# A change to a kernel

A Trainium2 kernel in Tile for eight cores. Each change is traced through the code before it is run; then its result is given, and at the end why.

## The inputs

From the reference program:

~~~python
D_MODEL = 2048
BATCH = 1
SEQ = 512
DEPTH = 1
CHUNK = 64
Q_BLOCK = 128
HEAD_DIM = 128
N_FOX_HEADS = D_MODEL // (2 * HEAD_DIM)
N_RET_HEADS = D_MODEL // (2 * HEAD_DIM)
D_FOX = N_FOX_HEADS * HEAD_DIM
D_RET = N_RET_HEADS * HEAD_DIM
D_MIX = D_FOX + D_RET
D_IN = 3 * D_FOX + N_FOX_HEADS + 4 * D_RET
N_GROUPS = 4
EXPERTS_PER_GROUP = 8
N_EXPERTS = N_GROUPS * EXPERTS_PER_GROUP
TOP_K = 2
D_EXPERT = D_MODEL // 4
MOE_BLOCK = 128
ROPE_BASE = 10000.0
EPS = 1e-6
FORGET_BIAS_INIT = 3.0
kernel_name = "hybrid_fox_retention_hmoe_adaln"
_drawn_inputs = setup_float32
def setup_float32(seed: int = 0) -> dict:
    key = jax.random.key(0)
    ks = jax.random.split(key, 20)
    L, D = DEPTH, D_MODEL
    nrm = jax.random.normal
    return {
        "x": nrm(ks[0], (BATCH, SEQ, D), jnp.float32),
        "c": nrm(ks[1], (BATCH, D), jnp.float32),
        "w_ada": nrm(ks[2], (L, D, 6 * D), jnp.float32) * D ** -0.5,
        "b_ada": 0.02 * nrm(ks[3], (L, 6 * D), jnp.float32),
        "norm1_w": 1.0 + 0.01 * nrm(ks[4], (L, D), jnp.float32),
        "w_in": nrm(ks[5], (L, D, D_IN), jnp.float32) * D ** -0.5,
        "forget_bias": FORGET_BIAS_INIT + 0.1 * nrm(ks[6], (L, N_FOX_HEADS), jnp.float32),
        "q_norm_w": 1.0 + 0.01 * nrm(ks[7], (L, HEAD_DIM), jnp.float32),
        "k_norm_w": 1.0 + 0.01 * nrm(ks[8], (L, HEAD_DIM), jnp.float32),
        "ret_norm_w": 1.0 + 0.01 * nrm(ks[9], (L, D_RET), jnp.float32),
        "w_out": nrm(ks[10], (L, D_MIX, D), jnp.float32) * D_MIX ** -0.5,
        "norm2_w": 1.0 + 0.01 * nrm(ks[11], (L, D), jnp.float32),
        "w_coarse": nrm(ks[12], (L, D, N_GROUPS), jnp.float32) * D ** -0.5,
        "b_coarse": 0.01 * nrm(ks[13], (L, N_GROUPS), jnp.float32),
        "w_fine": nrm(ks[14], (L, N_GROUPS, D, EXPERTS_PER_GROUP), jnp.float32) * D ** -0.5,
        "b_fine": 0.01 * nrm(ks[15], (L, N_GROUPS, EXPERTS_PER_GROUP), jnp.float32),
        "w1": nrm(ks[16], (L, N_EXPERTS, D, D_EXPERT), jnp.float32) * D ** -0.5,
        "w3": nrm(ks[17], (L, N_EXPERTS, D, D_EXPERT), jnp.float32) * D ** -0.5,
        "w2": nrm(ks[18], (L, N_EXPERTS, D_EXPERT, D), jnp.float32) * D_EXPERT ** -0.5,
    }
def setup_float32(seed=0):
    import zlib
    import numpy as np
    out = dict(_drawn_inputs(seed))
    spreads = {}
    factors = {'norm1_w': 4.779,
     'forget_bias': 2.883,
     'q_norm_w': 5.334,
     'k_norm_w': 4.419,
     'ret_norm_w': 3.284,
     'norm2_w': 2.886,
     'b_coarse': 3.705,
     'b_fine': 6.961}
    for name, (base, spread) in spreads.items():
        noise = np.random.default_rng([zlib.crc32(name.encode()), seed]).standard_normal(out[name].shape)
        drawn = base * np.exp(spread * noise) if base else spread * noise
        out[name] = __import__('jax').numpy.asarray(drawn.astype(out[name].dtype))
    for name, factor in factors.items():
        out[name] = (out[name] * factor).astype(out[name].dtype)
    return out
def setup_inputs():
    return {k: jnp.asarray(v).astype(jnp.bfloat16) for k, v in setup_float32(0).items()}
~~~

## The kernel

This version passes the check below.

~~~python
import numpy as np
import ml_dtypes
from contextlib import ExitStack
import concourse.bass as bass
import concourse.tile as tile
from concourse import mybir
from concourse.kernels.custom_comms.mesh import tile_mesh_allgather_device, tile_mesh_alltoall_device
F32 = mybir.dt.float32
BF = mybir.dt.bfloat16
F16 = mybir.dt.float16
AF = mybir.ActivationFunctionType
OP = mybir.AluOpType
AX = mybir.AxisListType
EPS = 1e-6
NEG = -1.0e30
GROUPS = [list(range(8))]
def input_shard_spec():
    return {}
def _consts():
    p = np.arange(128)
    c = {}
    k = np.arange(512)
    c["identb"] = np.eye(128, dtype=ml_dtypes.bfloat16)
    c["pack"] = np.concatenate([
        np.where(p[None, :] > p[:, None], NEG, 0.0),
        (p[:, None] < p[None, :]).astype(np.float32),
        np.broadcast_to(p[None, :], (128, 128)),
        -(k[None, :] >= p[:, None]).astype(np.float32)], 1).astype(ml_dtypes.bfloat16)
    pos = np.arange(512, dtype=np.float32)
    theta = (np.float32(10000.0) ** (-np.arange(64, dtype=np.float32) / np.float32(64))).astype(np.float32)
    ang = (pos[:, None] * theta[None, :]).astype(np.float32)
    cs = np.stack([np.cos(ang), np.sin(ang)], 1).astype(np.float32)
    c["cs"] = cs.reshape(4, 128, 2, 64).transpose(1, 0, 2, 3).copy()
    lg = np.log(1.0 - 2.0 ** (-5.0 - np.arange(8)))
    d = k[None, :] - p[:, None]
    dt = np.where(d >= 0, np.exp(lg[:, None, None] * np.maximum(d, 0)) * 128.0 ** -0.5, 0.0)
    c["dt"] = dt.astype(np.float32)
    return c
def kernel(tc, ins, outs):
    nc = tc.nc
    out = outs[0]
    V, S, G, T, SY = nc.vector, nc.scalar, nc.gpsimd, nc.tensor, nc.sync
    pid = nc.partition_id()
    ds = bass.ds
    C = _consts()
    dc = {n: nc.inline_tensor(a, name="k_" + n) for n, a in C.items()}
    K = 1024
    es = ExitStack()
    with es:
        keep = es.enter_context(tc.tile_pool(name="keep", bufs=1))
        big = es.enter_context(tc.tile_pool(name="big", bufs=1))
        tmp = es.enter_context(tc.tile_pool(name="tmp", bufs=2))
        ps = es.enter_context(tc.tile_pool(name="ps", bufs=8, space=bass.MemoryType.PSUM))
        def PS(shape, dt=F32):
            return ps.tile(shape, dt, name="psb", tag="b")
        def A(name, shape, dt, off):
            return big.tile(shape, dt, name=name, bufs=1, offset=int(off * K))
        def T2(name, shape, dt=F32):
            return tmp.tile(shape, dt, name=name, tag="t2", bufs=4)
        def rsqrt(o, i, n):
            m = tmp.tile([128, 4], F32, name="rs_m", bufs=2)[:, 0:o.shape[1]]
            y = tmp.tile([128, 4], F32, name="rs_y", bufs=2)[:, 0:o.shape[1]]
            u = tmp.tile([128, 4], F32, name="rs_u", bufs=2)[:, 0:o.shape[1]]
            V.tensor_scalar(m, i, 1.0 / n, EPS, OP.mult, OP.add)
            yi = y.bitcast(mybir.dt.int32)
            V.tensor_scalar(yi, m.bitcast(mybir.dt.int32), 1, None, OP.logical_shift_right)
            V.tensor_scalar(yi, yi, -1.0, float(0x5F3759DF), OP.mult, OP.add)
            for it in range(3):
                V.tensor_tensor(u, y, y, OP.mult)
                V.scalar_tensor_tensor(u, u, -0.5, m, OP.mult, OP.mult)
                V.scalar_tensor_tensor(o if it == 2 else y, u, 1.5, y, OP.add, OP.mult)
        vt = keep.tile([128, 128], BF, name="vt")
        V.memset(vt[:], 0.0)
        xn = A("xn", [128, 4, 2048], BF, 0)
        x_src = ins["x"][0].rearrange("(t p) d -> p t d", p=128)
        for t in range(4):
            S.dma_start(xn[:, t, :], x_src[:, t, :])
        ct = keep.tile([128, 16], BF, name="ct")
        G.dma_start(ct[:], ins["c"][0].rearrange("(p k) -> p k", p=128))
        ident = keep.tile([128, 128], BF, name="ident")
        SY.dma_start(ident[:], dc["identb"][:, :])
        SY.dma_start(vt[0:16, :], ins["norm1_w"][0].rearrange("(k p) -> k p", p=128))
        SY.dma_start(vt[16:32, :], ins["norm2_w"][0].rearrange("(k p) -> k p", p=128))
        ba = ins["b_ada"][0].rearrange("(j c) -> j c", j=6)[:, ds(pid * 256, 256)]
        G.dma_start(vt[32:44, :], ba.rearrange("j (h p) -> j h p", p=128))
        G.dma_start(vt[46:47, :], ins["q_norm_w"][:, :])
        G.dma_start(vt[47:48, :], ins["k_norm_w"][:, :])
        G.dma_start(vt[48:49, :], ins["ret_norm_w"][:, ds(pid * 128, 128)])
        fb = keep.tile([128, 1], BF, name="fb")
        G.dma_start(fb[:], ins["forget_bias"][0][ds(pid, 1)].partition_broadcast(128))
        wa_src = ins["w_ada"][0].rearrange("(p k) c -> p k c", k=16)
        wa = {}
        def load_ada(j, off):
            wa[j] = A("wa%d" % j, [128, 16, 256], BF, off)
            SY.dma_start(wa[j][:], wa_src[:, :, ds(pid * 256 + j * 2048, 256)])
        load_ada(1, 96)
        load_ada(0, 104)
        win = [A("win%d" % i, [128, 16, 128], BF, 64 + 4 * i) for i in range(7)]
        wf = keep.tile([128, 16, 8], BF, name="wf")
        pack = keep.tile([128, 896], BF, name="pack")
        maskn, tri, iota = pack[:, 0:128], pack[:, 128:256], pack[:, 256:384]
        cst = A("cst", [128, 4, 2, 64], F32, 136)
        dtab = A("dtab", [128, 512], F32, 140)
        win_src = ins["w_in"][0].rearrange("(k p) c -> p k c", p=128)
        segs = dict(qa=0, ka=1024, va=2048, qb=3080, kb=4104, vb=5128, gb=6152)
        order = ["qa", "ka", "va", "qb", "kb", "vb", "gb"]
        for i, sname in enumerate(order):
            SY.dma_start(win[i][:], win_src[:, :, ds(pid * 128 + segs[sname], 128)])
            if i == 1:
                SY.dma_start(wf[:], win_src[:, :, 3072:3080])
                SY.dma_start(pack[:], dc["pack"][:, :])
            if i == 2:
                SY.dma_start(cst[:], dc["cs"][:, :, :, :])
            if i == 4:
                SY.dma_start(dtab[:], dc["dt"][:, :, :][ds(pid, 1)].rearrange("o p q -> (o p) q"))
        wrb = keep.tile([128, 2, 36], BF, name="wrb")
        brow = keep.tile([128, 36], BF, name="brow")
        load_ada(4, 48)
        SY.dma_start(wrb[:, :, 0:4], ins["w_coarse"][0][ds(pid * 256, 256), :].rearrange("(h p) e -> p h e", p=128))
        load_ada(3, 56)
        for h in range(2):
            SY.dma_start(wrb[:, h, 4:36].rearrange("p (g e) -> p g e", g=4),
                         ins["w_fine"][0][:, ds(pid * 256 + h * 128, 128), :].rearrange("g p e -> p g e"))
        SY.dma_start(brow[:, 0:4], ins["b_coarse"][0].partition_broadcast(128))
        SY.dma_start(brow[:, 4:36], ins["b_fine"][0].rearrange("g e -> (g e)").partition_broadcast(128))
        load_ada(2, 112)
        load_ada(5, 120)
        wout = A("wout", [128, 16, 256], BF, 128)
        wo_src = ins["w_out"][0].rearrange("(k p) c -> p k c", p=128)
        SY.dma_start(wout[:], wo_src[:, :, ds(pid * 256, 256)])
        ones = keep.tile([128, 128], BF, name="ones")
        V.memset(ones[:], 1.0)
        onef = keep.tile([128, 1], F32, name="onef")
        V.memset(onef[:], 1.0)
        wts = []
        SLOT = [96, 16, 32, 64, 48, 80, 0]
        for e in range(4):
            for nm in ("w1", "w3", "w2"):
                i = len(wts)
                rows = 16 if nm != "w2" else 4
                cols = 512 if nm != "w2" else 2048
                w = A("x%d" % i, [128, rows, cols], BF, SLOT[i % 7])
                wts.append(w)
        def load_w(i):
            e, nm = i // 3, ("w1", "w3", "w2")[i % 3]
            w = wts[i]
            src = ins[nm][0][ds(pid * 4 + e, 1)].rearrange("o (k p) f -> p (o k) f", p=128)
            r = 8 if nm != "w2" else 2
            for q in range(2):
                SY.dma_start(w[:, q * r:(q + 1) * r, :], src[:, q * r:(q + 1) * r, :])
        pv = PS([128, 128], BF)
        T.transpose(pv[:], vt[:], ident[:])
        vec = keep.tile([128, 64], F32, name="vec")
        V.tensor_copy(vec[:], pv[:, 0:64])
        ce = keep.tile([128, 16], F32, name="ce")
        S.activation(ce[:], ct[:], AF.Exp, scale=-1.0)
        V.tensor_scalar(ce[:], ce[:], 1.0, None, OP.add)
        V.reciprocal(ce[:], ce[:])
        V.tensor_tensor(ce[:], ce[:], ct[:], OP.mult)
        chl = keep.tile([128, 16, 2], BF, name="chl")
        V.tensor_copy(chl[:, :, 0], ce[:])
        V.tensor_tensor(chl[:, :, 1], ce[:], chl[:, :, 0], OP.subtract)
        i16 = keep.tile([128, 128], F16, name="i16")
        V.tensor_copy(i16[:], ident[:])
        identf = keep.tile([128, 128], F32, name="identf")
        V.tensor_copy(identf[:], ident[:])
        mods = keep.tile([128, 6, 2], F32, name="mods")
        m2 = keep.tile([128, 6, 2], F32, name="m2")
        def ada(js):
            pm = PS([128, 6, 2, 2])
            for a, j in enumerate(js):
                for h in range(2):
                    for k in range(16):
                        T.matmul(pm[:, a, h, :], wa[j][:, k, h * 128:(h + 1) * 128], chl[:, k, :],
                                 start=(k == 0), stop=(k == 15))
            for a, j in enumerate(js):
                V.tensor_reduce(m2[:, j, :], pm[:, a, :, :], AX.X, OP.add)
                V.tensor_tensor(mods[:, j, :], m2[:, j, :], vec[:, 32 + 2 * j:34 + 2 * j], OP.add)
        ssq = keep.tile([128, 4], F32, name="ssq")
        rstd = keep.tile([128, 4], F32, name="rstd")
        junk = A("junk", [128, 2048], BF, 144)
        xh = A("xh", [128, 4, 2048], F16, 16)
        hT = A("hT", [128, 16, 512], F16, 32)
        for t in range(4):
            S.activation(junk[:], xn[:, t, :], AF.Square, accum_out=ssq[:, t:t + 1])
            rsqrt(rstd[:, t:t + 1], ssq[:, t:t + 1], 2048.0)
            V.tensor_scalar(xh[:, t, :], xn[:, t, :], rstd[:, t:t + 1], None, OP.mult)
            for k8 in range(2):
                px = PS([128, 8, 128], F16)
                for k in range(8):
                    kk = k8 * 8 + k
                    T.transpose(px[:, k, :], xh[:, t, kk * 128:(kk + 1) * 128], i16[:])
                (V.tensor_copy if k8 else S.copy)(hT[:, k8 * 8:k8 * 8 + 8, t * 128:(t + 1) * 128], px[:])
        xo = A("xo", [128, 4, 256], BF, 160)
        V.tensor_copy(xo[:], xn[:, :, ds(pid * 256, 256)])
        xoT = keep.tile([128, 2, 512], BF, name="xoT")
        for h in range(2):
            px = PS([128, 512], BF)
            for t in range(4):
                T.transpose(px[:, t * 128:(t + 1) * 128], xo[:, t, h * 128:(h + 1) * 128], ident[:])
            S.copy(xoT[:, h, :], px[:])
        ada([1, 0])
        ev1 = keep.tile([128, 8, 4], F32, name="ev1")
        snd1 = keep.tile([128, 4], F32, name="snd1")
        V.tensor_copy(snd1[:], mods[:, 0:2, :].rearrange("p j h -> p (j h)"))
        tile_mesh_allgather_device(tc, ev1[:], snd1[:], "R p f -> S p R f", replica_groups=GROUPS)
        a1 = keep.tile([128, 8, 2], F32, name="a1")
        V.scalar_tensor_tensor(a1[:], ev1[:, :, 2:4], 1.0, vec[:, 0:16].rearrange("p (r h) -> p r h", h=2), OP.add, OP.mult)
        h1 = A("h1", [128, 16, 512], F16, 0)
        for k in range(16):
            if k % 3 == 2:
                S.activation(h1[:, k, :], hT[:, k, :], AF.Identity, scale=a1[:, k // 2, k % 2:k % 2 + 1],
                             bias=ev1[:, k // 2, k % 2:k % 2 + 1])
            else:
                V.tensor_scalar(h1[:, k, :], hT[:, k, :], a1[:, k // 2, k % 2:k % 2 + 1],
                                ev1[:, k // 2, k % 2:k % 2 + 1], OP.mult, OP.add)
        va = keep.tile([128, 4, 128], F16, name="va")
        vb = keep.tile([128, 4, 128], F16, name="vb")
        wsg = keep.tile([128, 4, 128], F32, name="wsg")
        fz = keep.tile([128, 4], F32, name="fz")
        qT = keep.tile([128, 512], F16, name="qT")
        kT = keep.tile([128, 512], F16, name="kT")
        qbT = keep.tile([128, 512], F16, name="qbT")
        kbT = keep.tile([128, 512], F16, name="kbT")
        wqk = keep.tile([128, 1], F32, name="wqk")
        V.scalar_tensor_tensor(wqk[:], vec[:, 46:47], 128.0 ** -0.5, vec[:, 47:48], OP.mult, OP.mult)
        def seg(w, n=128):
            z = PS([128, 4, n])
            for t in range(4):
                for k in range(16):
                    T.matmul(z[:, t, :], h1[:, k, t * 128:(t + 1) * 128], w[:, k, 0:n], start=(k == 0), stop=(k == 15))
            return z
        def flipT(nat, dst, scale=None, eng="s"):
            pt = PS([128, 512])
            for t in range(4):
                T.transpose(pt[:, t * 128:(t + 1) * 128], nat[:, t, :], identf[:])
            if scale is not None:
                S.activation(dst, pt[:], AF.Copy, scale=scale)
            elif eng == "s":
                S.copy(dst, pt[:])
            else:
                V.tensor_copy(dst, pt[:])
        def normed(z, sname):
            sq = T2("sq_" + sname, [128, 4, 128])
            S.activation(sq[:], z[:], AF.Square)
            ss = tmp.tile([128, 4], F32, name="ss")
            V.tensor_reduce(ss[:], sq[:], AX.X, OP.add)
            rsqrt(ss[:], ss[:], 128.0)
            nat = T2("nat_" + sname, [128, 4, 128])
            V.tensor_tensor(nat[:], z[:], ss[:].unsqueeze(2).to_broadcast([128, 4, 128]), OP.mult)
            return nat
        def rope(z, dst):
            co = cst[:, :, 0, :].unsqueeze(2).to_broadcast([128, 4, 2, 64])
            si = cst[:, :, 1, :].unsqueeze(2).to_broadcast([128, 4, 2, 64])
            zz = z[:].rearrange("p t (h c) -> p t h c", h=2)
            r1 = T2("r1", [128, 4, 2, 64])
            r2 = T2("r2", [128, 4, 2, 64])
            V.tensor_tensor(r1[:], zz, co, OP.mult)
            V.tensor_tensor(r2[:], zz, si, OP.mult)
            nat = T2("natr", [128, 4, 128])
            V.tensor_tensor(nat[:, :, 0:64], r1[:, :, 0, :], r2[:, :, 1, :], OP.subtract)
            V.tensor_tensor(nat[:, :, 64:128], r1[:, :, 1, :], r2[:, :, 0, :], OP.add)
            flipT(nat, dst, eng="s")
        zq = seg(win[0])
        flipT(normed(zq, "q"), qT[:], scale=wqk[:])
        zk = seg(win[1])
        flipT(normed(zk, "k"), kT[:])
        zf = seg(wf, 8)
        V.tensor_copy(fz[:], zf[:, :, ds(pid, 1)].rearrange("p t o -> p (t o)"))
        zv = seg(win[2])
        S.copy(va[:], zv[:])
        fbf = keep.tile([128, 1], F32, name="fbf")
        V.tensor_copy(fbf[:], fb[:])
        V.tensor_scalar(fz[:], fz[:], fbf[:], None, OP.add)
        na = keep.tile([128, 4], F32, name="na")
        V.scalar_tensor_tensor(na[:], fz[:], -1.0, fz[:], OP.mult, OP.min)
        S.activation(na[:], na[:], AF.Exp)
        S.activation(na[:], na[:], AF.Ln, bias=1.0)
        lf = keep.tile([128, 4], F32, name="lf")
        V.scalar_tensor_tensor(lf[:], fz[:], 0.0, na[:], OP.min, OP.subtract)
        nu = A("nu", [128, 512], F32, 138)
        V.tensor_copy(nu[:], pack[:, 384:896])
        lfb = T2("lfb", [128, 4, 128])
        V.tensor_copy(lfb[:], lf[:].unsqueeze(2).to_broadcast([128, 4, 128]))
        pc = PS([128, 512])
        for j in range(4):
            T.matmul(pc[:, j * 128:512], lfb[:, j, :], nu[:, 0:512 - 128 * j], start=(j == 0), stop=(j == 3),
                     skip_group_check=True)
        ncB = A("ncB", [128, 512], F32, 142)
        V.tensor_copy(ncB[:], pc[:])
        mineF = keep.tile([128, 512], F16, name="mineF")
        mineR = keep.tile([128, 512], F16, name="mineR")
        for t in range(4):
            n = (t + 1) * 128
            sp = PS([128, 512])
            T.matmul(sp[:, 0:n], qT[:, t * 128:n], kT[:, 0:n], start=True, stop=False, skip_group_check=True)
            T.matmul(sp[:, t * 128:n], ident[:], maskn, start=False, stop=True, skip_group_check=True)
            s2 = T2("s2", [128, 512])
            V.tensor_tensor(s2[:, 0:n], sp[:, 0:n], ncB[:, 0:n], OP.add)
            mx = tmp.tile([128, 1], F32, name="mx")
            V.tensor_reduce(mx[:], s2[:, 0:n], AX.X, OP.max, negate=True)
            ph = tmp.tile([128, 512], F16, name="ph", tag="t1", bufs=4)
            l = tmp.tile([128, 1], F32, name="l")
            S.activation(ph[:, 0:n], s2[:, 0:n], AF.Exp, bias=mx[:], accum_out=l[:])
            V.reciprocal(l[:], l[:])
            V.tensor_scalar(ph[:, 0:n], ph[:, 0:n], l[:], None, OP.mult)
            pp = PS([128, 4, 128], F16)
            for k in range(t + 1):
                T.transpose(pp[:, k, :], ph[:, k * 128:(k + 1) * 128], i16[:])
            pTt = tmp.tile([128, 4, 128], F16, name="pTt", tag="t1", bufs=4)
            S.copy(pTt[:, 0:t + 1, :], pp[:, 0:t + 1, :])
            po = PS([128, 128])
            for k in range(t + 1):
                T.matmul(po[:], va[:, k, :], pTt[:, k, :], start=(k == 0), stop=(k == t))
            V.tensor_copy(mineF[:, t * 128:n], po[:])
        rope(seg(win[3]), qbT[:])
        rope(seg(win[4]), kbT[:])
        PTr = A("PTr", [128, 4, 512], F16, 160)
        for k in range(4):
            st = PS([128, 512])
            n = 512 - 128 * k
            T.matmul(st[:, 0:n], kbT[:, k * 128:(k + 1) * 128], qbT[:, k * 128:512], start=True, stop=True)
            V.tensor_tensor(PTr[:, k, k * 128:512], st[:, 0:n], dtab[:, 0:n], OP.mult)
        zvb = seg(win[5])
        S.copy(vb[:], zvb[:])
        evF = A("evF", [128, 8, 512], F16, 144)
        tile_mesh_allgather_device(tc, evF[:], mineF[:], "R p f -> S p R f", replica_groups=GROUPS)
        zg = seg(win[6])
        eg = T2("eg", [128, 4, 128])
        S.activation(eg[:], zg[:], AF.Exp, scale=-1.0)
        V.tensor_scalar(eg[:], eg[:], 1.0, None, OP.add)
        V.reciprocal(eg[:], eg[:])
        V.tensor_tensor(wsg[:], zg[:], eg[:], OP.mult)
        po = PS([128, 4, 128])
        for t in range(4):
            for k in range(t + 1):
                T.matmul(po[:, t, :], PTr[:, k, t * 128:(t + 1) * 128], vb[:, k, :], start=(k == 0), stop=(k == t))
        onat = normed(po, "o")
        ob = T2("ob", [128, 4, 128])
        V.tensor_tensor(ob[:], onat[:], wsg[:], OP.mult)
        flipT(ob, mineR[:], scale=vec[:, 48:49])
        evR = A("evR", [128, 8, 512], F16, 152)
        tile_mesh_allgather_device(tc, evR[:], mineR[:], "R p f -> S p R f", replica_groups=GROUPS)
        ada([4, 3])
        ada([2, 5])
        a2o = keep.tile([128, 2], F32, name="a2o")
        V.scalar_tensor_tensor(a2o[:], mods[:, 4, :], 1.0, vec[:, ds(pid * 2 + 16, 2)], OP.add, OP.mult)
        wrp = keep.tile([128, 2, 36], F32, name="wrp")
        wrf = keep.tile([128, 2, 36], F32, name="wrf")
        sh2b = tmp.tile([128, 2, 128], F32, name="sh2b", tag="t1", bufs=4)
        g2b_ = tmp.tile([128, 2, 128], F32, name="g2b_", tag="t1", bufs=4)
        for h in range(2):
            V.tensor_scalar(wrp[:, h, :], wrb[:, h, :], a2o[:, h:h + 1], None, OP.mult)
            V.tensor_copy(wrf[:, h, :], wrb[:, h, :])
            V.tensor_copy(sh2b[:, h, :], mods[:, 3, h:h + 1].to_broadcast([128, 128]))
            V.tensor_copy(g2b_[:, h, :], mods[:, 5, h:h + 1].to_broadcast([128, 128]))
        pg = PS([128, 300])
        for h in range(2):
            T.matmul(pg[:, h * 128:(h + 1) * 128], g2b_[:, h, :], identf[:], start=True, stop=True)
        for h in range(2):
            T.matmul(pg[:, 256:292], sh2b[:, h, :], wrf[:, h, :], start=(h == 0), stop=(h == 1))
        g2B = keep.tile([128, 256], F32, name="g2B")
        S.copy(g2B[:], pg[:, 0:256])
        ev2 = keep.tile([128, 8, 40], F32, name="ev2")
        snd2 = keep.tile([128, 40], F32, name="snd2")
        V.tensor_copy(snd2[:, 0:4], mods[:, 3:5, :].rearrange("p j h -> p (j h)"))
        V.tensor_copy(snd2[:, 4:40], pg[:, 256:292])
        tile_mesh_allgather_device(tc, ev2[:], snd2[:], "R p f -> S p R f", replica_groups=GROUPS)
        a2 = keep.tile([128, 8, 2], F32, name="a2")
        V.scalar_tensor_tensor(a2[:], ev2[:, :, 2:4], 1.0, vec[:, 16:32].rearrange("p (r h) -> p r h", h=2), OP.add, OP.mult)
        bias = keep.tile([128, 36], F32, name="bias")
        V.tensor_reduce(bias[:], ev2[:, :, 4:40].rearrange("p r f -> p f r"), AX.X, OP.add)
        V.tensor_tensor(bias[:], bias[:], brow[:], OP.add)
        for i in range(7):
            load_w(i)
        x1T = A("x1T", [128, 2, 512], F32, 112)
        sqT = A("sqT", [128, 2, 512], F32, 116)
        x1b = A("x1b", [128, 2, 512], BF, 120)
        x1s = A("x1s", [128, 4, 256], BF, 122)
        x1n = A("x1n", [128, 4, 256], F32, 124)
        pms = [PS([128, 512]) for _ in range(2)]
        for i, (ev, base) in enumerate(((evF, 0), (evR, 8))):
            for h in range(2):
                for r in range(8):
                    T.matmul(pms[h][:], wout[:, base + r, h * 128:(h + 1) * 128], ev[:, r, :],
                             start=(i == 0 and r == 0), stop=(i == 1 and r == 7))
        for h in range(2):
            V.scalar_tensor_tensor(x1T[:, h, :], pms[h][:], mods[:, 2, h:h + 1], xoT[:, h, :], OP.mult, OP.add)
            S.activation(sqT[:, h, :], x1T[:, h, :], AF.Square)
            V.tensor_copy(x1b[:, h, :], x1T[:, h, :])
        snd3 = keep.tile([128, 148], F32, name="snd3")
        pl = PS([128, 4, 37])
        for t in range(4):
            for h in range(2):
                T.matmul(pl[:, t, 0:36], x1T[:, h, t * 128:(t + 1) * 128], wrp[:, h, :], start=(h == 0), stop=(h == 1))
            for h in range(2):
                T.matmul(pl[:, t, 36:37], sqT[:, h, t * 128:(t + 1) * 128], onef[:], start=(h == 0), stop=(h == 1))
        V.tensor_copy(snd3[:], pl[:].rearrange("p a b -> p (a b)"))
        ev3 = A("ev3", [128, 8, 148], F32, 128)
        tile_mesh_allgather_device(tc, ev3[:], snd3[:], "R p f -> S p R f", replica_groups=GROUPS)
        pxb = PS([128, 4, 256], BF)
        for t in range(4):
            for h in range(2):
                T.transpose(pxb[:, t, h * 128:(h + 1) * 128], x1b[:, h, t * 128:(t + 1) * 128], ident[:])
        S.copy(x1s[:], pxb[:])
        xall = A("xall", [128, 8, 1024], BF, 144)
        tile_mesh_allgather_device(tc, xall[:], x1s[:].rearrange("p t c -> p (t c)"), "R p f -> S p R f", replica_groups=GROUPS)
        for half in range(2):
            pxf = PS([128, 2, 256])
            for t2 in range(2):
                for h in range(2):
                    T.transpose(pxf[:, t2, h * 128:(h + 1) * 128],
                                x1T[:, h, (half * 2 + t2) * 128:(half * 2 + t2 + 1) * 128], identf[:])
            S.copy(x1n[:, half * 2:half * 2 + 2, :], pxf[:])
        lsum = keep.tile([128, 148], F32, name="lsum")
        V.tensor_reduce(lsum[:], ev3[:].rearrange("p r f -> p f r"), AX.X, OP.add)
        l4 = lsum[:].rearrange("p (t f) -> p t f", t=4)
        rs2 = keep.tile([128, 4], F32, name="rs2")
        rsqrt(rs2[:], l4[:, :, 36], 2048.0)
        lg = keep.tile([128, 4, 36], F32, name="lg")
        for t in range(4):
            V.scalar_tensor_tensor(lg[:, t, :], l4[:, t, 0:36], rs2[:, t:t + 1], bias[:], OP.mult, OP.add)
        cm = keep.tile([128, 4], F32, name="cm")
        V.tensor_reduce(cm[:], lg[:, :, 0:4], AX.X, OP.max)
        dcx = keep.tile([128, 4, 4], F32, name="dcx")
        V.tensor_tensor(dcx[:], lg[:, :, 0:4], cm[:].unsqueeze(2).to_broadcast([128, 4, 4]), OP.subtract)
        ecx = keep.tile([128, 4, 4], F32, name="ecx")
        S.activation(ecx[:], dcx[:], AF.Exp)
        pgr = keep.tile([128, 4], F32, name="pgr")
        gneg = keep.tile([128, 4, 4], F32, name="gneg")
        V.tensor_scalar(gneg[:], dcx[:], 0.0, NEG, OP.is_lt, OP.mult)
        fm = keep.tile([128, 4, 32], F32, name="fm")
        V.tensor_tensor(fm[:].rearrange("p t (g e) -> p t g e", g=4), lg[:, :, 4:36].rearrange("p t (g e) -> p t g e", g=4),
                        gneg[:].unsqueeze(3).to_broadcast([128, 4, 4, 8]), OP.add)
        t1 = keep.tile([128, 4], F32, name="t1")
        V.tensor_reduce(t1[:], fm[:], AX.X, OP.max)
        k1 = keep.tile([128, 4, 32], F32, name="k1")
        V.tensor_tensor(k1[:], fm[:], t1[:].unsqueeze(2).to_broadcast([128, 4, 32]), OP.is_equal)
        fm2 = keep.tile([128, 4, 32], F32, name="fm2")
        V.scalar_tensor_tensor(fm2[:], k1[:], 2 * NEG, fm[:], OP.mult, OP.add)
        t2_ = keep.tile([128, 4], F32, name="t2_")
        V.tensor_reduce(t2_[:], fm2[:], AX.X, OP.max)
        k2 = keep.tile([128, 4, 32], F32, name="k2")
        V.tensor_tensor(k2[:], fm2[:], t2_[:].unsqueeze(2).to_broadcast([128, 4, 32]), OP.is_equal)
        k1o, k2o = k1[:, :, ds(pid * 4, 4)], k2[:, :, ds(pid * 4, 4)]
        sel = keep.tile([128, 4, 4], BF, name="sel")
        srs = keep.tile([128, 4, 4], F32, name="srs")
        V.tensor_tensor(sel[:], k1o, k2o, OP.add)
        pp_ = PS([128, 4, 4])
        for t in range(4):
            for j in range(t + 1):
                T.matmul(pp_[:, t, :], (tri if j == t else ones[:]), sel[:, j, :], start=(j == 0), stop=(j == t))
        V.tensor_tensor(srs[:], sel[:], rs2[:].unsqueeze(2).to_broadcast([128, 4, 4]), OP.mult)
        pos = keep.tile([128, 4, 4], F32, name="pos")
        V.tensor_copy(pos[:], pp_[:])
        Gm = A("Gm", [128, 4, 4, 128], BF, 116)
        Sg = A("Sg", [128, 4, 4, 128], BF, 120)
        ST = A("ST", [128, 4, 512], BF, 112)
        XG = A("XG", [128, 16, 4, 128], BF, 128)
        Y = A("Y", [128, 4, 2048], BF, 144)
        def mk_gather(e2):
            for e in (2 * e2, 2 * e2 + 1):
                for t in range(4):
                    V.tensor_scalar(Gm[:, t, e, :], iota, pos[:, t, e:e + 1], srs[:, t, e:e + 1], OP.is_equal, OP.mult)
            for k in range(16):
                px = PS([128, 2, 128])
                for t in range(4):
                    T.matmul(px[:], xall[:, k // 2, t * 256 + (k % 2) * 128:t * 256 + (k % 2) * 128 + 128],
                             Gm[:, t, 2 * e2:2 * e2 + 2, :], start=(t == 0), stop=(t == 3))
                sc, sh = a2[:, k // 2, k % 2:k % 2 + 1], ev2[:, k // 2, k % 2:k % 2 + 1]
                if k % 2:
                    S.activation(XG[:, k, 2 * e2:2 * e2 + 2, :], px[:], AF.Identity, scale=sc, bias=sh)
                else:
                    V.tensor_scalar(XG[:, k, 2 * e2:2 * e2 + 2, :], px[:], sc, sh, OP.mult, OP.add)
        mk_gather(0)
        mk_gather(1)
        ed = keep.tile([128, 4], F32, name="ed")
        V.tensor_tensor(ed[:], t2_[:], t1[:], OP.subtract)
        S.activation(ed[:], ed[:], AF.Exp)
        V.tensor_reduce(pgr[:], ecx[:], AX.X, OP.add)
        V.reciprocal(pgr[:], pgr[:])
        gd = keep.tile([128, 4], F32, name="gd")
        V.tensor_scalar(gd[:], ed[:], 1.0, None, OP.add)
        V.reciprocal(gd[:], gd[:])
        V.tensor_tensor(gd[:], gd[:], pgr[:], OP.mult)
        V.tensor_tensor(ed[:], ed[:], gd[:], OP.mult)
        gt = keep.tile([128, 4, 4], F32, name="gt")
        gt2 = keep.tile([128, 4, 4], F32, name="gt2")
        V.tensor_tensor(gt[:], k1o, gd[:].unsqueeze(2).to_broadcast([128, 4, 4]), OP.mult)
        V.tensor_tensor(gt2[:], k2o, ed[:].unsqueeze(2).to_broadcast([128, 4, 4]), OP.mult)
        V.tensor_tensor(gt[:], gt[:], gt2[:], OP.add)
        for e in range(4):
            for t in range(4):
                V.tensor_scalar(Sg[:, e, t, :], iota, pos[:, t, e:e + 1], gt[:, t, e:e + 1], OP.is_equal, OP.mult)
            for i in (3 * e + 7, 3 * e + 8, 3 * e + 9):
                if i < 12:
                    load_w(i)
            w1t, w3t, w2t = wts[3 * e:3 * e + 3]
            pa = PS([128, 4, 128])
            pb = PS([128, 4, 128])
            for w, p_ in ((w1t, pa), (w3t, pb)):
                for m in range(4):
                    for k in range(16):
                        T.matmul(p_[:, m, :], w[:, k, m * 128:(m + 1) * 128], XG[:, k, e, :],
                                 start=(k == 0), stop=(k == 15))
            pst = PS([128, 512], BF)
            for t in range(4):
                T.transpose(pst[:, t * 128:(t + 1) * 128], Sg[:, e, t, :], ident[:])
            V.tensor_copy(ST[:, e, :], pst[:])
            sa = T2("sa", [128, 4, 128])
            S.activation(sa[:], pa[:], AF.Silu)
            hid = tmp.tile([128, 4, 128], BF, name="hid", tag="t1", bufs=4)
            V.tensor_tensor(hid[:], sa[:], pb[:], OP.mult)
            for q in range(4):
                py = PS([128, 512])
                for m in range(4):
                    T.matmul(py[:], hid[:, m, :], w2t[:, m, q * 512:(q + 1) * 512], start=(m == 0), stop=(m == 3))
                if q % 2:
                    S.copy(Y[:, e, q * 512:(q + 1) * 512], py[:])
                else:
                    V.tensor_copy(Y[:, e, q * 512:(q + 1) * 512], py[:])
        for hf in range(2):
            PY = A("PY%d" % hf, [128, 8, 2, 256], BF, 80 + 8 * hf)
            for t2 in range(2):
                t = hf * 2 + t2
                for q in range(4):
                    pd = PS([128, 512])
                    for e in range(4):
                        T.matmul(pd[:], ST[:, e, t * 128:(t + 1) * 128], Y[:, e, q * 512:(q + 1) * 512],
                                 start=(e == 0), stop=(e == 3))
                    (S.copy if q % 2 else V.tensor_copy)(PY[:, q * 2:q * 2 + 2, t2, :], pd[:].rearrange("p (s c) -> p s c", s=2))
            RY = A("RY%d" % hf, [128, 8, 512], BF, 0 + 8 * hf)
            tile_mesh_alltoall_device(tc, RY[:], PY[:].rearrange("p s t c -> p s (t c)"), "R p S f -> S p R f", replica_groups=GROUPS)
            fin = keep.tile([128, 2, 256], BF, name="fin%d" % hf)
            pf_ = PS([128, 512])
            for r in range(8):
                T.matmul(pf_[:], ident[:], RY[:, r, :], start=(r == 0), stop=(r == 7))
            ft = T2("ft", [128, 2, 256])
            V.tensor_tensor(ft[:], pf_[:].rearrange("p (t c) -> p t c", t=2),
                            g2B[:].unsqueeze(1).to_broadcast([128, 2, 256]), OP.mult)
            V.tensor_tensor(fin[:], ft[:], x1n[:, hf * 2:hf * 2 + 2, :], OP.add)
            FA = A("FA%d" % hf, [128, 8, 512], BF, 96 + 8 * hf)
            tile_mesh_allgather_device(tc, FA[:], fin[:].rearrange("p t c -> p (t c)"), "R p f -> S p R f", replica_groups=GROUPS)
            for t2 in range(2):
                t = hf * 2 + t2
                (SY if t % 2 else S).dma_start(
                    out[0][t * 128:(t + 1) * 128, :].rearrange("p (r c) -> p r c", r=8),
                    FA[:, :, t2 * 256:(t2 + 1) * 256])
~~~

## The check

Each version is built for the chip and then run in the instruction-level simulator with its race detector on. The run must end, and the outputs must be finite and agree with the reference within bounds. A version can fail by a data race, a semaphore race, a deadlock, NaN or inf, wrong values, a read of memory that it has not written, or a refusal by the build. The simulator fills memory that was never written with NaN and refuses most reads of bytes that still belong to an earlier tile. Tile gives a tile its slot at its first write; tiles of one tag take their slots in the order in which the code first writes them, while other ready work may be reordered; a deadlock over slots is found when the kernel is built. The race detector takes semaphore waits and drains, with what follows from them, as order. Queue order serves between TensorE's matmuls and transposes, except in the row-tile case below; on another engine it does not order a compute instruction's write after an earlier compute instruction's read, whatever the distance. It also counts as data races, when nothing orders them, two engines on one PSUM bank and 32-partition quadrant, reads included; two matmuls from different row tiles of one tiling mode into one bank and quadrant; and two Pool instructions in which different Q7 cores both read or both write the same 16 partitions, the cores being counted from each operand's start partition. A wait on an engine's compute instruction covers its earlier compute instructions. Most reads of SBUF or PSUM bytes last written under another tensor's name are refused, padding included.

## Change 1, to the kernel above

~~~diff
--- before.py
+++ after.py
@@ -58,36 +58,25 @@
         def T2(name, shape, dt=F32):
             return tmp.tile(shape, dt, name=name, tag="t2", bufs=4)
         def rsqrt(o, i, n):
-            m = tmp.tile([128, 4], F32, name="rs_m", bufs=2)[:, 0:o.shape[1]]
-            y = tmp.tile([128, 4], F32, name="rs_y", bufs=2)[:, 0:o.shape[1]]
-            u = tmp.tile([128, 4], F32, name="rs_u", bufs=2)[:, 0:o.shape[1]]
-            V.tensor_scalar(m, i, 1.0 / n, EPS, OP.mult, OP.add)
-            yi = y.bitcast(mybir.dt.int32)
-            V.tensor_scalar(yi, m.bitcast(mybir.dt.int32), 1, None, OP.logical_shift_right)
-            V.tensor_scalar(yi, yi, -1.0, float(0x5F3759DF), OP.mult, OP.add)
-            for it in range(3):
-                V.tensor_tensor(u, y, y, OP.mult)
-                V.scalar_tensor_tensor(u, u, -0.5, m, OP.mult, OP.mult)
-                V.scalar_tensor_tensor(o if it == 2 else y, u, 1.5, y, OP.add, OP.mult)
+            G.tensor_scalar(o, i, n * EPS, -0.5, OP.add, OP.pow)
         vt = keep.tile([128, 128], BF, name="vt")
-        V.memset(vt[:], 0.0)
         xn = A("xn", [128, 4, 2048], BF, 0)
         x_src = ins["x"][0].rearrange("(t p) d -> p t d", p=128)
-        for t in range(4):
-            S.dma_start(xn[:, t, :], x_src[:, t, :])
         ct = keep.tile([128, 16], BF, name="ct")
+        ident = keep.tile([128, 128], BF, name="ident")
+        fb = keep.tile([128, 1], BF, name="fb")
+        ba = ins["b_ada"][0].rearrange("(j c) -> j c", j=6)[:, ds(pid * 256, 256)]
         G.dma_start(ct[:], ins["c"][0].rearrange("(p k) -> p k", p=128))
-        ident = keep.tile([128, 128], BF, name="ident")
         SY.dma_start(ident[:], dc["identb"][:, :])
-        SY.dma_start(vt[0:16, :], ins["norm1_w"][0].rearrange("(k p) -> k p", p=128))
-        SY.dma_start(vt[16:32, :], ins["norm2_w"][0].rearrange("(k p) -> k p", p=128))
-        ba = ins["b_ada"][0].rearrange("(j c) -> j c", j=6)[:, ds(pid * 256, 256)]
+        S.dma_start(vt[0:16, :], ins["norm1_w"][0].rearrange("(k p) -> k p", p=128))
+        SY.dma_start(vt[44:45, :], ins["q_norm_w"][:, :])
         G.dma_start(vt[32:44, :], ba.rearrange("j (h p) -> j h p", p=128))
-        G.dma_start(vt[46:47, :], ins["q_norm_w"][:, :])
-        G.dma_start(vt[47:48, :], ins["k_norm_w"][:, :])
-        G.dma_start(vt[48:49, :], ins["ret_norm_w"][:, ds(pid * 128, 128)])
-        fb = keep.tile([128, 1], BF, name="fb")
+        S.dma_start(vt[16:32, :], ins["norm2_w"][0].rearrange("(k p) -> k p", p=128))
+        SY.dma_start(vt[45:46, :], ins["k_norm_w"][:, :])
+        G.dma_start(vt[46:47, :], ins["ret_norm_w"][:, ds(pid * 128, 128)])
         G.dma_start(fb[:], ins["forget_bias"][0][ds(pid, 1)].partition_broadcast(128))
+        for t in range(4):
+            SY.dma_start(xn[:, t, :], x_src[:, t, :])
         wa_src = ins["w_ada"][0].rearrange("(p k) c -> p k c", k=16)
         wa = {}
         def load_ada(j, off):
@@ -148,10 +137,10 @@
             r = 8 if nm != "w2" else 2
             for q in range(2):
                 SY.dma_start(w[:, q * r:(q + 1) * r, :], src[:, q * r:(q + 1) * r, :])
-        pv = PS([128, 128], BF)
-        T.transpose(pv[:], vt[:], ident[:])
+        pv = PS([128, 64], BF)
+        T.transpose(pv[:, 0:47], vt[0:47, :], ident[0:47, 0:47])
         vec = keep.tile([128, 64], F32, name="vec")
-        V.tensor_copy(vec[:], pv[:, 0:64])
+        V.tensor_copy(vec[:, 0:47], pv[:, 0:47])
         ce = keep.tile([128, 16], F32, name="ce")
         S.activation(ce[:], ct[:], AF.Exp, scale=-1.0)
         V.tensor_scalar(ce[:], ce[:], 1.0, None, OP.add)
@@ -184,7 +173,7 @@
         for t in range(4):
             S.activation(junk[:], xn[:, t, :], AF.Square, accum_out=ssq[:, t:t + 1])
             rsqrt(rstd[:, t:t + 1], ssq[:, t:t + 1], 2048.0)
-            V.tensor_scalar(xh[:, t, :], xn[:, t, :], rstd[:, t:t + 1], None, OP.mult)
+            V.tensor_scalar(xh[:, t, :], xn[:, t, :], rstd[:, t:t + 1], 2048.0 ** 0.5, OP.mult, OP.mult)
             for k8 in range(2):
                 px = PS([128, 8, 128], F16)
                 for k in range(8):
@@ -223,7 +212,7 @@
         qbT = keep.tile([128, 512], F16, name="qbT")
         kbT = keep.tile([128, 512], F16, name="kbT")
         wqk = keep.tile([128, 1], F32, name="wqk")
-        V.scalar_tensor_tensor(wqk[:], vec[:, 46:47], 128.0 ** -0.5, vec[:, 47:48], OP.mult, OP.mult)
+        V.scalar_tensor_tensor(wqk[:], vec[:, 44:45], 128.0 ** 0.5, vec[:, 45:46], OP.mult, OP.mult)
         def seg(w, n=128):
             z = PS([128, 4, n])
             for t in range(4):
@@ -261,6 +250,8 @@
             V.tensor_tensor(nat[:, :, 0:64], r1[:, :, 0, :], r2[:, :, 1, :], OP.subtract)
             V.tensor_tensor(nat[:, :, 64:128], r1[:, :, 1, :], r2[:, :, 0, :], OP.add)
             flipT(nat, dst, eng="s")
+        rnw = keep.tile([128, 1], F32, name="rnw")
+        V.tensor_scalar(rnw[:], vec[:, 46:47], 128.0 ** 0.5, None, OP.mult)
         zq = seg(win[0])
         flipT(normed(zq, "q"), qT[:], scale=wqk[:])
         zk = seg(win[1])
@@ -338,7 +329,7 @@
         onat = normed(po, "o")
         ob = T2("ob", [128, 4, 128])
         V.tensor_tensor(ob[:], onat[:], wsg[:], OP.mult)
-        flipT(ob, mineR[:], scale=vec[:, 48:49])
+        flipT(ob, mineR[:], scale=rnw[:])
         evR = A("evR", [128, 8, 512], F16, 152)
         tile_mesh_allgather_device(tc, evR[:], mineR[:], "R p f -> S p R f", replica_groups=GROUPS)
         ada([4, 3])
@@ -417,6 +408,7 @@
         l4 = lsum[:].rearrange("p (t f) -> p t f", t=4)
         rs2 = keep.tile([128, 4], F32, name="rs2")
         rsqrt(rs2[:], l4[:, :, 36], 2048.0)
+        V.tensor_scalar(rs2[:], rs2[:], 2048.0 ** 0.5, None, OP.mult)
         lg = keep.tile([128, 4, 36], F32, name="lg")
         for t in range(4):
             V.scalar_tensor_tensor(lg[:, t, :], l4[:, t, 0:36], rs2[:, t:t + 1], bias[:], OP.mult, OP.add)
~~~

### Trace

1. The diff in order.
   - `rsqrt`: three scratch tiles and the Newton iteration on V become one `G.tensor_scalar(o, i, n * EPS, -0.5, OP.add, OP.pow)`; tags rs_m, rs_y, rs_u vanish.
   - Loads: the `V.memset(vt[:], 0.0)` goes; norm1_w and norm2_w move to S; q, k and ret rows move to 44, 45, 46; the xn loads move from S to SY, after the small loads.
   - `pv` becomes [128, 64] BF; the transpose takes `vt[0:47, :]` and `ident[0:47, 0:47]`; `vec` gets columns 0:47 only.
   - `xh` gains a second factor 2048 ** 0.5.
   - `wqk` reads columns 44 and 45, with constant 128 ** 0.5.
   - New keep tile `rnw`; the ret `flipT` uses it.
   - `rs2` is multiplied in place by 2048 ** 0.5.

2. Does the new rsqrt lose a factor? It gives (i + n·EPS)^-0.5 = n^-0.5 · (i/n + EPS)^-0.5, so each caller must supply sqrt(n). There are five call sites by value.
   - xh: n = 2048; x · rstd · 45.25 restores it. The order is mult, mult in fp32 before the F16 write.
   - q and k: n = 128 each. Each normed tensor lacks 11.31, so the product lacks 128. The old constant 128^-0.5 times 128 is 128^0.5, the new constant. `wqk` is applied once, to qT; kT has no scale. The logits match.
   - o: `onat` lacks 11.31; `rnw` = w · 128^0.5 supplies it. `wsg` multiplies in between and is linear.
   - rs2: lacks 45.25 and is multiplied right after. The readers `lg` and `srs` both come after that line in program order.
   No call is left without its factor, and none receives it twice.

3. Is the G operation legal in its memories? The inputs are `ssq[:, t:t+1]` (SBUF keep), `ss[:]` (SBUF tmp) and `l4[:, :, 36]`, a view of `lsum` (SBUF, [128, 4] at step 37). The outputs are `rstd`, `ss` and `rs2`, all SBUF. The Trainium skill's PSUM page bars GpSimd from PSUM; in `normed` the PSUM operand z is read by S and V only. Both scalars are immediates, and dtypes are F32. As to `OP.pow` on this engine, the Trainium skill does not say; nothing printed forbids it.

4. Can pow give NaN? The bases are sums of squares plus a positive constant: 2048e-6 = 0.002 or 128e-6. For `rs2` the base is the sum over 8 cores of column 36, which is the matmul of `sqT` with `onef`, non-negative. All are finite and positive.

5. Ordering of the G instruction among its neighbours. For t = 0: S writes `ssq[:, 0:1]` through accum_out, G reads it and writes `rstd[:, 0:1]`, V reads that for `xh`. Tile makes these cross-engine waits from the tile accesses. In `normed`, V reduces into `ss`, G rewrites it in place, and V reads it broadcast. `ss` alternates over two buffers; the third call (o) reuses the first slot, whose V reader becomes a release that is waited for. For `rs2`, V writes `lsum`, G writes `rs2`, V rescales in place, V reads: each dependence is on tracked tiles. In place on G, element j is read and written by the same lane, and all operands start at partition 0, so core k touches only 16k..16k+15 in every one of these instructions. Pool instructions on the same partitions therefore pair the same core with itself. No overlap between different cores arises.

6. Could the G queue deadlock with communication helpers or DMAs? The helper bodies are not printed. In what is printed, the o-norm precedes the evR send and follows the evF call on all eight cores alike; the evF send needs only `mineF`, which needs only the q/k norms, traced earlier. The rs2 call needs ev3, sent earlier. Every core runs the same sequence, so a G wait for an earlier gather is met by sends that do not depend on a later G instruction. The printed lines hold no cycle.

7. Rows of `vt` without the memset: who writes 0..46? S writes 0:16 and 16:32, G writes 32:44 (6 × 2 = 12 rows), SY writes 44:45 and 45:46, G writes 46:47. That is 16 + 16 + 12 + 3 = 47, with no gap and no overlap, so the three queues need no order among themselves. Rows 47..127 stay unwritten; does anything read them? The transpose takes `vt[0:47, :]` only, and no other line reads `vt`.

8. The transpose: in [47, 128], identity [47, 47], out `pv[:, 0:47]` of [128, 47], bf16. The contraction covers partitions 0..46, all written. An odd count of 2-byte elements matters: the Trainium skill's PSUM page says slots are written in pairs and a partnerless last slot is paired with zero. The pairs are (0,1)...(44,45), and 46 with a zero at 47. `pv` is [128, 64], so column 47 lies inside it, and it is not read. Each of 0..46 lands at its own address, since the run starts on a 4-byte boundary with unit step. `V.tensor_copy(vec[:, 0:47], pv[:, 0:47])` reads exactly these and writes fp32. The tile still takes one bank, and the next user of that slot waits for the V read. The smaller K uses a smaller row tile at row 0, in its own bank, before any other writer there.

9. Columns of `vec` read later: 0:16, 16:32, `ds(pid*2+16, 2)` up to 16+14+2 = 32, `32+2j:34+2j` with j = 5 reaching 44, then 44, 45, 46. None reaches 47. Old indices: 46 → 44 (q), 47 → 45 (k), 48 → 46 (ret); all three uses changed, the last through `rnw`. Does b_ada still sit at 32? Yes, row 32 + 2j + h.

10. `rnw` is written by V before the first `seg`; its reader, S in `flipT` on `mineR`, is a per-partition [128, 1] F32 scale after the transpose, where partition is head dim, the same axis as `vec[:, 48:49]` had.

11. The xn loads on SY: four loads of 128 partitions each into `xn[:, t, :]`; S Square and V read after a wait on the DMA. They come before the `load_ada` and win loads on SY, none of which waits on xn consumers at that point: wa at 96 and 104 and win at 64 to 92 are first writers. So nothing at the head of the SY queue blocks them. xn at 0..16 K is later overwritten by `h1`, whose write waits for the `xo` copy and the Square and xh reads.

12. Space: `rnw` adds 4 bytes per partition, while six 16-byte scratch buffers leave. No growth.

13. Weighing: factors, rows, columns and lane ranges close. The riskiest new access is the 47-wide bf16 transpose without the memset; it is closed by the slice `vt[0:47, :]` with 47 written rows and the copy limited to `pv[:, 0:47]`. The residual doubt is the builder's acceptance of pow on GpSimd and of the odd width. A pass is the forecast.

Verdict before the run: it passes the check (chance of passing: 85 in 100).

### Result

The version was refused by the build.

~~~text
AssertionError: tensor_scalar on nc.gpsimd: op0=add and op1=pow must each be one of bypass, add, subtract, mult, max, min, is_equal, is_gt, is_ge, is_le, is_lt, the Pool engine's TENSOR_SCALAR op set (neuron-cc: NCC_IXCG966 "Instruction engine check failed (Pool)"; a bit-vector op pair is a Vector-engine-only form there, NCC_IBIR766). not_equal and the bit-vector ops run on nc.vector.tensor_scalar; divide, pow, mod and abs_max on neither engine's tensor_scalar
~~~

## Trying a fix

The message refuses `tensor_scalar` on `nc.gpsimd` with op0=add and op1=pow: pow is outside the Pool engine's listed set, and the message places it on neither engine's `tensor_scalar`. The only printed line with that pair is the one the change put into `rsqrt`, `G.tensor_scalar(o, i, n * EPS, -0.5, OP.add, OP.pow)`, so all its callers (xh, q, k, o, rs2) fall with it; no other printed line uses pow. Changing G to V would be refused too. A repair has to give (i + n·EPS)^-0.5 from permitted ops, unscaled, since the callers now supply sqrt(n). Mending the helper's body serves all callers: add, mult and products stay on G, while the right shift of the seed, a bit-vector op, must run on V, as in the passing kernel.

~~~diff
--- before.py
+++ after.py
@@ -59,5 +59,16 @@
             return tmp.tile(shape, dt, name=name, tag="t2", bufs=4)
         def rsqrt(o, i, n):
-            G.tensor_scalar(o, i, n * EPS, -0.5, OP.add, OP.pow)
+            m = tmp.tile([128, 4], F32, name="rs_m", bufs=2)[:, 0:o.shape[1]]
+            y = tmp.tile([128, 4], F32, name="rs_y", bufs=2)[:, 0:o.shape[1]]
+            u = tmp.tile([128, 4], F32, name="rs_u", bufs=2)[:, 0:o.shape[1]]
+            G.tensor_scalar(m, i, n * EPS, None, OP.add)
+            yi = y.bitcast(mybir.dt.int32)
+            V.tensor_scalar(yi, m.bitcast(mybir.dt.int32), 1, None, OP.logical_shift_right)
+            V.tensor_scalar(yi, yi, -1.0, float(0x5F3759DF), OP.mult, OP.add)
+            for it in range(3):
+                G.tensor_tensor(u, y, y, OP.mult)
+                G.tensor_tensor(u, u, m, OP.mult)
+                G.tensor_scalar(u, u, -0.5, 1.5, OP.mult, OP.add)
+                G.tensor_tensor(o if it == 2 else y, u, y, OP.mult)
         vt = keep.tile([128, 128], BF, name="vt")
         xn = A("xn", [128, 4, 2048], BF, 0)
~~~

Every G `tensor_scalar` now uses add or mult, and the shift stands on V in its former form. Three Newton steps give the unscaled root, so the callers' factors still match. The scratch tiles return at their former size and tags. New risks are the handoffs between G and V, which Tile orders, and Pool pairs, whose operands all start at partition 0. The 47-wide transpose, never yet reached by a run, is the main remaining doubt; a pass is likely. Chance of passing: 84 in 100.

The patched version passed the check.

The run confirms that the build accepts the split `rsqrt` and that the rest of the change, the 47-row transpose included, holds with it; the patched version was not run on a chip. The patch cures the fault. It gives up the single instruction: the scratch tiles return, and each call crosses from G to V for the seed and back. Putting the Newton rounds on V too would be another mend.

## Why change 1 failed

The rule is the builder's, and it comes from the message: each of the two operations of a Pool `tensor_scalar` must be on that engine's list, of which `add` is a member and `pow` is not. Before the change, `rsqrt` ran wholly on V and reached the power by a shift, a multiply-add and Newton rounds, so no power operation was asked of any engine.

On a chip. The build refuses this version, so no program exists and nothing reaches a chip.

The trace in hindsight. Step 3 went wrong. It asked whether the G operation was legal and ended on `OP.pow` with "nothing printed forbids it". It tested memories, dtypes and immediates, then let the absence of a printed rule count as permission. Step 13 named the doubt and still forecast a pass.

The code offered a warning: every `V.tensor_scalar` printed in the old kernel uses arithmetic, comparison or shift operations, none uses pow, and the removed `rsqrt` spent a bit shift and three Newton rounds to avoid a power. That made pow in `tensor_scalar`, on another engine, an untried form.

The factor count in step 2, the 47 rows in step 7 and the index shift in step 9 recount correctly, and the patched version passed with all three in place. Step 6 is too narrow where it says that `mineF` needs only the q/k norms: it also needs `va` and `ncB`, and through `h1` the four `rstd` calls and the first gather `ev1`. All of these come earlier in the code, so its finding of no cycle stands. Step 12 is loose: it counts six buffers of 16 data bytes and ignores allocation padding, which leaves its finding of no growth unaffected.

To carry over. When a change moves arithmetic to GpSimd `tensor_scalar`, check each of its two operations against that engine's permitted set; an operation such as pow that no passing `tensor_scalar` uses is an open build risk, not a closed point.
